# A change to a kernel

A Trainium2 kernel in Tile. Each change is traced through the code before it is run; then its result is given, and at the end why.

## The inputs

From the reference program:

~~~python
D_MODEL = 1024
BATCH = 1
SEQ = 512
DEPTH = 2
HEAD_DIM = 64
ATT_HEADS = 6
CONV_GROUPS = 4
RWKV_HEADS = 6
ATT_W = ATT_HEADS * HEAD_DIM
CONV_W = CONV_GROUPS * HEAD_DIM
RWKV_W = RWKV_HEADS * HEAD_DIM
D_MIX = ATT_W + CONV_W + RWKV_W
DIFF_HALF = HEAD_DIM // 2
CONV_K = 3
DECAY_LORA = 64
ICLR_LORA = 64
GATE_LORA = 128
RWKV_SPLITS = (RWKV_W, RWKV_W, RWKV_W, DECAY_LORA, ICLR_LORA, GATE_LORA)
RWKV_COLS = 3 * RWKV_W + DECAY_LORA + ICLR_LORA + GATE_LORA
N_IN = 3 * ATT_W + 3 * CONV_W + RWKV_COLS
D_FF = 4 * D_MODEL
Q_BLOCK = 128
NORM_EPS = 1e-6
GN_EPS = 64e-5
kernel_name = 'hymba_diffattn_shortconv_rwkv7'
_drawn_inputs = setup_inputs
def setup_inputs(seed: int = 0) -> dict:
    key = jax.random.key(seed)
    ks = iter(jax.random.split(key, 32))
    f32 = jnp.float32
    nrm = lambda shape, scale: jax.random.normal(next(ks), shape, f32) * scale
    uni = lambda shape: jax.random.uniform(next(ks), shape, f32)
    L = DEPTH
    return {
        'x': nrm((BATCH, SEQ, D_MODEL), 1.0),
        'norm_mix_g': 1.0 + nrm((L, D_MODEL), 0.02),
        'w_in': nrm((L, D_MODEL, N_IN), D_MODEL ** -0.5),
        'lam_q1': nrm((L, DIFF_HALF), 0.1),
        'lam_k1': nrm((L, DIFF_HALF), 0.1),
        'lam_q2': nrm((L, DIFF_HALF), 0.1),
        'lam_k2': nrm((L, DIFF_HALF), 0.1),
        'subln_g': 1.0 + nrm((L, HEAD_DIM), 0.02),
        'conv_w': nrm((L, CONV_K, CONV_W), CONV_K ** -0.5),
        'shift_mu': uni((L, RWKV_COLS)),
        'rwkv_w0': -6.0 + 5.0 * uni((L, RWKV_W)),
        'rwkv_w_up': nrm((L, DECAY_LORA, RWKV_W), 0.1 * DECAY_LORA ** -0.5),
        'rwkv_a0': nrm((L, RWKV_W), 0.1),
        'rwkv_a_up': nrm((L, ICLR_LORA, RWKV_W), 0.5 * ICLR_LORA ** -0.5),
        'rwkv_g_up': nrm((L, GATE_LORA, RWKV_W), GATE_LORA ** -0.5),
        'rwkv_k_k': 0.85 + nrm((L, RWKV_W), 0.02),
        'rwkv_k_a': 1.0 + nrm((L, RWKV_W), 0.02),
        'rwkv_r_k': nrm((L, RWKV_HEADS, HEAD_DIM), 0.1),
        'lnx_g': 1.0 + nrm((L, RWKV_W), 0.02),
        'lnx_b': nrm((L, RWKV_W), 0.02),
        'w_out': nrm((L, D_MIX, D_MODEL), D_MIX ** -0.5),
        'norm_mlp_g': 1.0 + nrm((L, D_MODEL), 0.02),
        'w_mlp_up': nrm((L, D_MODEL, D_FF), D_MODEL ** -0.5),
        'w_mlp_down': nrm((L, D_FF, D_MODEL), D_FF ** -0.5),
        'final_norm_g': 1.0 + nrm((D_MODEL,), 0.02),
    }
def setup_inputs(seed=0):
    import zlib
    import numpy as np
    out = dict(_drawn_inputs(seed))
    spreads = {}
    factors = {'lam_q1': 4.0,
     'subln_g': 4.887,
     'rwkv_w_up': 8.0,
     'rwkv_a0': 3.852,
     'rwkv_k_k': 5.642,
     'rwkv_k_a': 6.025,
     'lnx_g': 8.0,
     'lnx_b': 7.828,
     'final_norm_g': 2.87}
    for name, (base, spread) in spreads.items():
        noise = np.random.default_rng([zlib.crc32(name.encode()), seed]).standard_normal(out[name].shape)
        drawn = base * np.exp(spread * noise) if base else spread * noise
        out[name] = __import__('jax').numpy.asarray(drawn.astype(out[name].dtype))
    for name, factor in factors.items():
        out[name] = (out[name] * factor).astype(out[name].dtype)
    return out
~~~

## The kernel

This version passes the check below. Parts that the changes do not touch are left out, as marked.

~~~python
import math
from contextlib import ExitStack
import numpy as np
import concourse.bass as bass
import concourse.tile as tile
from concourse import mybir
from concourse._compat import with_exitstack
F32 = mybir.dt.float32
F32R = mybir.dt.float32r
BF16 = mybir.dt.bfloat16
I32 = mybir.dt.int32
U8 = mybir.dt.uint8
AF = mybir.ActivationFunctionType
ALU = mybir.AluOpType
AX = mybir.AxisListType
PSUM = bass.MemoryType.PSUM
L = 2
D = 1024
S = 512
P = 128
NK = D // P
NB = S // P
C = 64
NCH = S // C
HD = 64
ATT_H = 6
EPS = 1e-6
GN_EPS = 64e-5
DECAY = math.exp(-0.5)
N_KG = 4
NG_IN = 26
NG_OUT = 8
NG_UP = 32
NG_DN = 32
K_ORD = (0, 5, 3, 1, 6, 4, 2, 7)
OUT_CUT = (4, 8)
PLAN = ((24, 18, 15, 0, 3, 21, 6, 25, 1, 19, 16, 4, 22, 7, 20, 17, 2, 5, 11, 13, 8, 12, 9, 14, 23, 10),
        (24, 18, 25, 15, 0, 6, 3, 21, 19, 1, 16, 11, 4, 7, 22, 2, 20, 17, 5, 9, 13, 12, 8, 23, 14, 10))
HEAD = (24, 18, 15)
MIX = 3
NUP = 3
SIDE = ("xyxyyyxyyxxyyxxxyyyxxxyyyyxxy",
        "xxxxxyxxyyyyyxyxxyyyyyyxyxyyy")
SIDED = [("f", i) for i in range(1, NK)] + [(k, t) for k in "kbcpne" for t in range(3)] + [(k, i) for k in "zy" for i in range(2)]
OWN = (0, 5)
LO = ("xxxxxxyxyxyyyxxxyyyyyxyxxyyyyyyyxxxxyyyyxyyyyxxyxxxyyyyyyyyyyxxxxyyxxxxxxy",
      "xyxyyxxxyyxxyyxyxxyxyyxyyyyyyxxxyyyxyxyyyyyyyxxxxxyyyyyyyyyyxyxyxxxxyyxxyy")
ORDER = (
         "g d10 e w e m w x m w m x m2 x m q m3 w x e m w e m2 x m2 w x m d2 e m3 d3 e m3 q2 m3 d q2 e q e q d5 w2 e w x e x d4 m3 q2 x d2 m2 e m2 e "
         "d m2 q e m2 q m4 e k q m3 e m3 q2 m3 k4 q e k m5 k3 m7 n3 w y m2 w2 m2 x d2 m3 n2 g y m6 k g d k m3 k g2 m k2 m4 g m g m2 w m2 g m2 g x m3 "
         "d g5 m2 g2 m3 A w g m4 g y A2 d m4 A2 m3 g m2 g2 w m y h m6 R g3 d R2 g R m4 w m2 g m g4 y R m3 R d m R m2 A2 m h R2 m w m3 A x d A m2 A m "
         "R m A2 m R3 m2 A2 m2 R3 m w x m A m2 A m5 d m4 R3 w m4 x R2 m4 d m4 g2 R2 w A m A y A7 m2 d m A R4 A5 m11 w y R2 m A2 m d A2 m A m r A2 R r "
         "A m4 A3 m w y R2 r h A3 R9 r d r2 m3 A2 h2 R3 m A m A3 R m2 r A2 m2 r R3 m4 w m A3 m2 R r2 y R m5 A2 r2 R2 d A m A2 r m A m2 A r m3 r3 A B "
         "w y R A B m4 R r d A2 r R3 m3 r A R r B3 r A R2 A h w r2 m2 r2 A2 m4 x d A m r2 A r m2 A3 r m2 A3 r2 m r m S A w m4 S2 y m r m r A2 d r m4 "
         "A3 m r S m w A3 m A2 m2 x m A2 m4 r m d A2 m4 S2 h w m4 A2 S A x h m A2 d r2 m3 r m4 w r2 m4 y A2 m4 A r3 d m4 h S2 r S A w y A2 B2 d m3 r5 "
         "B m A2 r A S B m B A2 S B r4 m2 B m2 A2 r2 S B2 S2 m r B r2 w m2 B R2 S4 R m3 y A d m S m3 A R S2 A2 R A2 R5 m5 R3 w A3 R2 m3 A y R2 A2 m3 "
         "A R2 A2 R m3 R2 m3 d w y R3 m R2 d S R m4 S m2 S R2 m4 S2 B w y d S5 B m3 B s3 m4 A S R m5 S2 w R A S2 B y A m4 s3 R m S d A m2 B2 A m5 B3 "
         "s2 B2 w S4 s T2 s x S s S s m3 B T d B m s B2 T m4 s B m3 s2 S m3 B2 w S m2 s x m B2 m2 S2 B4 m d s B m5 B w T B m3 s S2 m B2 s2 T2 m4 B2 s "
         "m x d B T m2 B3 s2 w m2 T s m2 x m B s B m2 S T B T s T d S m3 B m2 B s B s2 T w C s2 m4 s B C3 T2 B3 m s3 m5 s B2 m C B y m3 R w y s m3 B2 "
         "m2 R3 d2 B T2 S3 s m3 B S T2 m s3 w s m3 B2 S y S R2 C2 B2 C2 m4 s2 d s C T2 C m2 R B C2 S2 B3 s T m C m2 s5 m4 B3 w B s C B y C s4 m3 B m "
         "d B2 m4 B2 s5 B w B2 m2 S m B3 m2 U S2 m4 S B x d B3 m3 B S B S3 w m B m2 B3 m2 B m S4 m3 B2 m4 B S2 w S B m2 S2 B3 y2 S B3 m S d2 m3 B S "
         "U2 m3 S2 m3 U B S3 B2 w S T B S3 B S T m2 T2 m3 B3 S B T B y T B2 d T2 t T2 m5 B m2 C t w m3 t T m2 y C B T C S T2 d m4 S m t3 T4 m3 w m B "
         "m T m2 x t T3 B2 m3 C3 m2 T m2 t2 C w C S m4 V T C2 t2 C2 S d T C m C S t C m3 C2 t2 C m4 t3 m w x C S C3 d m3 C3 t2 m3 t S y C m4 t m d C3 "
         "w m2 t C U t2 m C U C m x C2 d m2 t C3 m3 U m3 t2 w m3 U C2 t2 m7 C4 t2 m x U w m2 C3 d m3 t C t3 x m4 V m V m2 t C2 V t m3 d m3 C w y C m4 "
         "t C m2 d C2 t C m w m2 C m2 t3 m2 C2 T t m2 B2 m4 T4 w m C6 y t d C t T m2 T C2 t m2 y U T C d m2 C2 U T2 t2 C3 t m C3 t C m3 t w m2 C2 m3 "
         "t2 y T C t3 T t2 C2 m d T V S C5 S m2 t m5 t2 C2 m2 w V y m2 o m t m d C T3 V C3 m3 C5 T V2 T m2 T C m T w m2 V o m y m3 C2 T3 d m6 C w T3 "
         "o C2 T2 C T y d m3 T2 C m3 V T2 C m2 C4 m T2 m4 T w T2 C2 y o d T m3 C m3 T4 m6 w y m o m T C m3 C m T d T m3 C m2 w m o m4 y m3 d m4 w T "
         "m4 x o T3 m2 T d m6 T w m2 o T m8 x d m3 w o m2 x m2 i m2 p m3 i d m2 w m4 o p x d i m3 p m4 w m o m3 i m3 y p2 m2 d m4 o m3 w y p m6 p d "
         "m3 w m o m3 x m2 p2 d m5 w m2 o m3 x m p2 m d m5 w m o m5 x p2 m4 i m d m4 o i m2 i w m p m3 i2 m p m2 x m2 i3 N m d w i2 m i2 m6 x N m5 w "
         "x m9 N2 m2 w y m N m34 ",
         "d3 w e x q d e w q y d w m4 x m3 d m q e g m d m2 d q e m w m4 y m2 n d n m n m5 w m n y m n m3 d g m3 g m g m3 g w m4 x m4 d m g m2 g m3 w "
         "g m x g m4 g2 m g d g m3 g3 w m2 g2 x m3 g m6 h m d R g2 m w g4 m R2 m5 g6 m R h2 m5 g y h w m2 d m2 y d h m3 h2 m5 R m3 w x h m6 h R3 m4 d "
         "m w x m R d m3 R m2 R3 m2 R6 m3 w A m2 R2 y m4 A m4 d w R m7 R2 m5 R2 w m4 A2 x y A m4 d2 R6 r R m3 r m2 w m2 R m2 r y m8 d R5 r3 A2 R4 w m "
         "R2 m4 R A2 m3 A r x m2 R m2 A2 w m2 A2 m2 r x m3 r m2 A3 r d m2 r2 m A d r w m A2 r R m3 y r m2 R2 m2 A2 r2 A2 m R2 m d A r m w R r3 A2 R2 "
         "m2 r A2 m2 R2 A x A d r3 m2 A m2 R3 A2 r3 m2 A r m2 A2 r2 A3 w m2 r S A m3 r2 A S2 m4 y A2 d r A r2 m4 S w A m2 A2 y m A2 m2 A2 m d m2 A2 r "
         "m4 A2 w m4 x B m A d A2 m3 A4 B m3 A m w r2 m4 A m r3 m5 A m3 A y d r3 A B2 m w y r S A2 r B S d S r3 m r A m2 S2 A2 r5 A S r m2 A S4 m2 A "
         "S2 r4 R A3 m A2 S m S m R2 A S w A m3 S m S2 R A y A2 m d m R3 m2 A2 m3 R4 m3 A w y m R3 m A2 m R m R2 m A2 d m2 R2 m2 A2 w m R2 A U y m A2 "
         "R m2 A d A3 m2 R3 S A4 S m3 R m R2 A R A S A R m3 A2 w m5 y A2 R m4 d B R A m3 R m B w A S A2 x B d m4 R m3 A2 B S4 B2 s S2 B A2 B2 A2 s R "
         "m A m2 B2 m3 S s w m3 B x A3 m4 B2 d A S R2 s2 S3 s m S R m3 R2 S5 m2 s m2 w m s2 S s m3 s m3 x w m2 A d m2 s m y m A m A B A s m2 d m3 S "
         "B2 w m2 s A S B m2 y B s m4 d S2 m B3 m2 B3 S m2 B s m3 S s2 B2 s m4 B2 w y S2 B s B2 s m2 d m C m2 s2 C w B2 m3 S2 s2 x B2 m2 s B d S2 m2 "
         "C3 m s2 B S m2 B s2 B m B2 S s w S2 s2 B2 m2 s m T s m s B2 m T2 m4 s2 m y d B m3 w B3 T m4 x B3 d m4 B5 m3 s m3 w m2 s2 m T s2 m5 y B m w "
         "y m3 d2 m3 B2 T2 s T3 s5 B m2 B s3 B T10 s B m3 s4 m2 T m s2 C2 m s3 C T B m2 B4 C w y S C2 B2 S m4 C m2 C B2 S2 d C2 B4 C B m2 w y S2 B2 S "
         "B2 m3 B2 S m d B m3 S3 B S m3 w B S3 m3 B S y S m B2 m S3 d B m B4 m2 B S m S m3 T B S2 B2 S B w B2 m2 y d S m S B T2 m B2 m3 B m3 B m3 T2 "
         "S B3 S2 B T w y B T U d T3 B t U2 B3 t T3 m5 t m2 B3 U2 B S T m5 T3 t3 w B S2 m T m2 T x d T2 m4 T t2 m3 t2 m3 w t V m2 t2 m2 x m2 t2 m2 d "
         "t m3 t w m4 B t x m d m t m3 T t2 m4 w t T2 C B2 m2 C m3 x C6 m C5 m2 C m C t d m3 t w C m2 C m t3 C x m2 C2 m2 d C t3 C2 m2 C2 m2 t m2 t C "
         "T w t2 m3 C m C2 T t T m2 t2 m C T2 y C d C m C3 m3 t m C2 U m2 w y m3 C m4 d S C2 m3 S w y U C S2 d C3 T C T C2 m t m2 C m5 t2 C T B t2 m4 "
         "T2 w C m2 t C2 m S t3 C B T3 y d C U t5 C t U m2 V2 m2 U V C2 m2 t2 m2 t C t S C3 t2 m3 C4 t m t S m2 t T w y C4 V2 T2 m3 C3 d m2 w C4 o y "
         "C3 d V m5 T5 C m3 C2 m2 C2 m T C2 T m T m C m4 T2 C w T2 m o C m3 T3 y d m2 w C V2 m y m4 T C T m C2 o m T C4 T C d V m6 C2 m2 T3 C w T3 C2 "
         "V o m y T d T C3 T m5 C2 m3 T2 m C4 m o m3 w m y m3 d m5 w o m2 x m9 d C T m4 w o y C T3 d m3 T C3 m3 T2 m3 o m4 w x m4 d m3 w o m5 p i m2 "
         "y m2 d i m5 o m2 w x m3 i2 p m2 p m5 w d o m3 p m x m3 d m p m2 o m w m2 x m2 p m5 p d m2 w o m3 p m5 x p m3 d w m o m2 y m2 p m2 d m p m5 "
         "w m2 o y m5 p2 d m2 i m4 w o m3 i2 m3 i p m2 i p m4 x i2 N w m3 i5 m2 d m5 x m w y m4 N m4 N m4 N m2 w y m N m33 ")
SLOTS = (
         "cp/rk 010 "
         "cp/ro 010 "
         "cp/rr 10 "
         "cp/rsx 01201201 "
         "cp/ry 010 "
         "cp/ys 010 "
         "dp/dkhi 010 "
         "dp/dklo 010 "
         "dp/dm 010 "
         "dp/dn 010 "
         "dp/dqhi 010 "
         "dp/dqlo 010 "
         "mp/av 012 "
         "mp/dc 010 "
         "mp/ks 010101 "
         "mp/lw 012 "
         "mp/mix 01201210 "
         "mp/mx 012301230123012301230123012301230123012301230123 "
         "mp/oss 010 "
         "mp/pe1 01010010100 "
         "mp/pp 011001100110011001100110011001100110011001100110 "
         "mp/qs 010101 "
         "mp/s0q 010 "
         "mp/sm4 012301230123012301230123 "
         "mp/ta 010101010 "
         "mp/tc 010110 "
         "mp/tp 01234510245245414312051023042345340012002051031024 "
         "mp/tq 010101010101 "
         "mp/ty 010101010 "
         "ps/at 101010101010101010101010101010101010101010101010101010101010101010101010101010101010 "
         "ps/mm 01011101010001010101010101010101010101010 "
         "ps/rp 01233303103210321031230123012301230123231021302130213203131203102310202130123012301230123012301230101320312 "
         "wp/raw 01201201210210210210210210210210210210210210210210210210210210210210210210 "
         "wp/sq 101011010101010 "
         "wp/whi 01201201201201201201201201201201201201201201201201201201201201201201 "
         "wp/wlo 01201201201201201201201201201201201201201201201201201201201201201201 ",
         "cp/rk 010 "
         "cp/ro 010 "
         "cp/rr 01 "
         "cp/rsx 01201201 "
         "cp/ry 010 "
         "cp/ys 010 "
         "dp/dkhi 010 "
         "dp/dklo 010 "
         "dp/dm 010 "
         "dp/dn 010 "
         "dp/dqhi 010 "
         "dp/dqlo 010 "
         "mp/av 012 "
         "mp/dc 010 "
         "mp/ks 010101 "
         "mp/lw 012 "
         "mp/mix 01201021 "
         "mp/mx 012301230123012301230123012301230123012301230123 "
         "mp/oss 010 "
         "mp/pe1 01010101010 "
         "mp/pp 011001100110011001100110011001100110011001100110 "
         "mp/qs 010101 "
         "mp/s0q 010 "
         "mp/sm4 012301230123012301230123 "
         "mp/ta 010101010 "
         "mp/tc 010100 "
         "mp/tp 01234510245325432412450314231435432501423124154130 "
         "mp/tq 010101010101 "
         "mp/ty 010101010 "
         "ps/at 010101010101010101010101010101010101010101010101010101010101010101010101010101010101 "
         "ps/mm 01010100101010101010110101010101010101010101 "
         "ps/rp 10321032103210321023102310231023102021301230123012301230130231203131023012302130120312031203210303120132 "
         "wp/raw 12012012012012010210210210210210210210210210210210210210210210210210210210 "
         "wp/sq 101010101 "
         "wp/whi 01201201201201201201201201201201201201201201201201201201201201201201201201 "
         "wp/wlo 01201201201201202102102102102102102102102102102102102102102102102102102102 ")
NG = NG_IN + NG_OUT + NG_UP + NG_DN
N_ONE = 8
WHOLE = 5
PT = 1
N_TWO = (NG_UP - N_ONE) // 2
MID = tuple(range(N_ONE)) + tuple(N_ONE + i + N_TWO * j for i in range(N_TWO) for j in range(2))
C_GMIX, C_GMLP, C_SUB, C_CONV, C_MU = 0, 8, 16, 17, 23
C_A0, C_KK, C_KA, C_RK, C_LG, C_LB = 34, 37, 40, 43, 46, 49
C_W0 = 52
N_PRM = 55
K_ID, K_RUN, K_GM, K_LV = 0, 128, 256, 384
K_M16 = K_LV + C
K_BO2 = K_M16 + C
N_CST = K_BO2 + 2
K_CENT, K_BONE = N_CST, N_CST + P
K_CAUS = N_CST + 2 * P
def _constants():
    c = np.zeros((P, K_CAUS + S), np.float32)
    i = np.arange(P)
    same = (i[:, None] // C) == (i[None, :] // C)
    c[:, K_ID:K_ID + P] = np.eye(P)
    c[:, K_RUN:K_RUN + P] = (np.arange(S) % C != 0).astype(np.uint8).view(np.float32)
    c[:, K_CENT:K_CENT + P] = np.eye(P) - np.where(same, 1.0 / HD, 0.0)
    c[:, K_BONE:K_BONE + P] = same
    s = (i % C)[:, None]
    t = np.arange(C)[None, :]
    c[:, K_GM:K_GM + C] = s < t
    c[:, K_GM + C:K_GM + 2 * C] = s <= t
    m = 16
    c[:, K_LV:K_LV + C] = (s // (2 * m) == t // (2 * m)) & ((s // m) % 2 == 0) & ((t // m) % 2 == 1)
    c[:, K_M16:K_M16 + C] = s // m == t // m
    c[:, K_CAUS + S - P:K_CAUS + S] = np.where(i[None, :] <= i[:, None], 0.0, -3.0e38)
    c[:, K_BO2] = i < C
    c[:, K_BO2 + 1] = i >= C
    return c
def drive(work, order):
    for run in order.split():
        for _ in range(int(run[1:] or 1)):
            if next(work[run[0]], True) is None:
                raise RuntimeError("a step before what it needs: " + run)
    left = dict(work)
    while left:
        for k in list(left):
            if next(left[k], left) is left:
                del left[k]
class Pool:
    turn, base, table = {}, {}, {}
    def __init__(self, pool, name):
        self.pool, self.name = pool, name
    def tile(self, shape, dtype, tag, name, bufs=1):
        if bufs > 1 and SLOTS[0]:
            key = self.name + "/" + tag
            left = self.table.get(key)
            i = (self.base.get(key, 0) + left.pop() if left else self.turn.get(key, 0)) % bufs
            self.turn[key] = i + 1
            tag, bufs = f"{tag}.{i}", 1
        return self.pool.tile(shape, dtype, tag=tag, bufs=bufs, name=name)
    @classmethod
    def begin(cls, l):
        cls.base = {k: v for k, v in cls.turn.items() if k[:2] != "mp"}
        w = SLOTS[l].split()
        cls.table = {(k if k[:2] != "mp" else f"mp{l}" + k[2:]): [int(c) for c in reversed(v)] for k, v in zip(w[::2], w[1::2])}
    @classmethod
    def end(cls):
        if any(cls.table.values()):
            raise RuntimeError("tiles missing")
        cls.table = {}
@with_exitstack
def tile_trunk(ctx: ExitStack, tc: tile.TileContext, xT, wts, prm_d, cst_d, lora_d, gup_d, lam_d, fin_d, out):
    nc = tc.nc
    act, dve, pool = nc.scalar, nc.vector, nc.gpsimd
    def side(l, k, t):
        return dve if SIDE[l][SIDED.index((k, t))] == "x" else pool
    class Tensor:
        prev = None
        def matmul(self, *a, **k):
            ins = nc.tensor.matmul(*a, **k)
            self.prev = ins.ins
            return ins
        def transpose(self, *a, **k):
            ins = nc.tensor.transpose(*a, **k)
            self.prev = ins.ins
            return ins
    pe = Tensor()
    Pool.turn, Pool.table = {}, {}
    cp = Pool(ctx.enter_context(tc.tile_pool(name="cp", bufs=1)), "cp")
    wp = Pool(ctx.enter_context(tc.tile_pool(name="wp", bufs=2)), "wp")
    ps = Pool(ctx.enter_context(tc.tile_pool(name="ps", bufs=2, space=PSUM)), "ps")
    dp = Pool(ctx.enter_context(tc.tile_pool(name="dp", bufs=2, space=bass.MemoryType.DRAM)), "dp")
    def psum(tag, bufs, name):
        return ps.tile([P, 512], F32, tag=tag, bufs=bufs, name=name)
    prm = [cp.tile([P, N_PRM], F32, tag=f"prm{l}", name=f"prm{l}") for l in range(L)]
    nc.scalar.dma_start(prm[0], prm_d[0])
    x = [cp.tile([P, S], F32, tag=f"x{j}", name=f"x{j}") for j in range(NK)]
    xv = xT.rearrange("(j p) s -> j p s", p=P)
    cst = cp.tile([P, N_CST], F32, tag="cst", name="cst")
    fin = cp.tile([P, NK], F32, tag="fin", name="fin")
    caus = cp.tile([P, S], F32, tag="caus", name="caus")
    ident = cst[:, K_ID:K_ID + P]
    runs = cst[:, K_RUN:K_RUN + P].bitcast(U8)
    exact = cp.tile([P, 2, P], F32R, tag="exact", name="exact")
# ... lines 266 to 268 left out
    fixed = cp.tile([P, 9], F32, tag="ones1", name="ones1")
# ... lines 270 to 273 left out
    rr0 = cp.tile([P, NB], F32, tag="rr", bufs=2, name="rr0")
    WB = 3
    lean = [False]
    spare, turn = [None], [0]
    def weights(g, k0=0, k1=NK, home=None):
        for a in range(k0, k1, 4):
# ... lines 280 to 285 left out
            raw = pool_.tile([P, 4, P], F32, tag=tags[0], bufs=bufs, name=f"raw{g}_{a}")
            nc.sync.dma_start(raw[:, :n].rearrange("p k c -> p (k c)"), wts[g, :, a * P:(a + n) * P])
            if home is None:
                hi, lo = [pool_.tile([P, 4, P], F32R, tag=t, bufs=bufs, name=f"w{p}{g}_{a}") for p, t in zip(("hi", "lo"), tags[1:])]
# ... lines 290 to 295 left out
    def mm3_steps(out_ps, w, acts, n=NK):
        for k, ((whi, wlo), (ahi, alo)) in enumerate(zip(w, acts)):
            pe.matmul(out_ps, whi, ahi, start=(k == 0), stop=False)
            pe.matmul(out_ps, whi, alo, start=False, stop=False)
            pe.matmul(out_ps, wlo, ahi, start=False, stop=(k == n - 1))
            if k % 2 and k < n - 1:
                yield
    def mm3(out_ps, w, acts, n=NK):
        for _ in mm3_steps(out_ps, w, acts, n):
            pass
    def root_steps(y, x, n, add=None):
        if add is None:
            xx = cp.tile([P, 48], F32, tag="rsx", bufs=3, name="rsx")[:, :n]
            yield dve.tensor_scalar(xx, x, 1.0 / D, EPS, ALU.mult, ALU.add)
        else:
            xx = cp.tile([P, 48], F32, tag="rsx", bufs=3, name="rsx")[:, :n]
            yield pool.tensor_tensor(xx, x, add, ALU.add)
        yield pool.tensor_tensor(y, xx, mhalf.to_broadcast([P, n]), ALU.pow)
    nrm = {}
    def norm_tile(j, key):
        if j == 0:
            acc = wp.tile([P, S], F32, tag="acc", bufs=1, name=f"acc{key}")
            nrm[key] = [acc]
            act.activation(acc, x[j], AF.Square)
        else:
            sq = wp.tile([P, S], F32, tag="sq", bufs=2, name=f"sq{key}_{j}")
            act.activation(sq, x[j], AF.Square)
            dve.tensor_tensor(nrm[key][0], nrm[key][0], sq, ALU.add)
    def scaled(j, gcol, key):
        hi = cp.tile([P, S], F32R, tag=f"ahi{j}", name=f"ahi{key}_{j}")
        lo = cp.tile([P, S], F32R, tag=f"alo{j}", name=f"alo{key}_{j}")
        act.activation(hi, x[j], AF.Identity, scale=gcol)
        dve.scalar_tensor_tensor(lo, x[j], gcol, hi.bitcast(F32), ALU.mult, ALU.subtract)
        return hi, lo
    zero = wp.tile([P, S], BF16, tag="sq", bufs=2, name="zero")
# ... lines 331 to 335 left out
    drv = [cp.tile([P, 16], F32, tag=f"drv{l}", name=f"drv{l}") for l in range(L)]
    nlam = cp.tile([P, L], F32, tag="nlam", name="nlam")
    def got(d, k):
        while k not in d:
            yield
        return d[k]
    LATE = 2
    def entry(ready, l):
        for j in range(NK - LATE if l else 0, NK):
            yield from got(ready, ("x", j))
            gcol = prm[l][:, C_GMIX + j:C_GMIX + j + 1]
            hi = cp.tile([P, S], F32R, tag=f"ahi{j}", name=f"ahim{l}_{j}")
            lo = cp.tile([P, S], F32R, tag=f"alo{j}", name=f"alom{l}_{j}")
            acts[j] = (hi, lo)
            yield act.activation(hi, x[j], AF.Identity, scale=gcol)
            yield dve.scalar_tensor_tensor(lo, x[j], gcol, hi.bitcast(F32), ALU.mult, ALU.subtract)
    def entry_norm(ready, l):
        for j in range(NK - LATE if l else 0, NK):
            yield from got(ready, ("x", j))
            if j == 0:
                acc = wp.tile([P, S], F32, tag="acc", bufs=1, name="accm0")
                nrm["m0"] = [acc]
                yield act.activation(acc, x[0], AF.Square)
            else:
                acc = nrm[f"m{l}"][0]
                sq = wp.tile([P, S], F32, tag="sq", bufs=2, name=f"sqm{l}_{j}")
# ... lines 362 to 365 left out
    def constants(ready):
# ... lines 367 to 380 left out
        lsum = cp.tile([P, 12], F32, tag="lsum", name="lsum")[:, :2 * L].rearrange("p (a b) -> p a b", b=2)
        yield dve.tensor_reduce(lsum, lpr, AX.X, ALU.add)
        lexp = cp.tile([P, L, 2], F32, tag="lexp", name="lexp")
# ... lines 384 to 391 left out
    def last_group(fp, wbase, mids):
        g, H = N_KG - 1, S // 2
        mine = mids[8 * g:8 * g + 8]
        acc = wp.tile([P, S], F32, tag="acc", bufs=1, name="accF")
        act.activation(cp.tile([P, NB], F32, tag="rr", bufs=2, name="rrF")[:, :1], ones1, AF.Sqrt)
        def group(j, home=None):
            return weights(wbase + NG_IN + NG_OUT + NG_UP + 8 * g + j, home=home)
        def evac(j, pt, q):
            w = q.stop - q.start
            dve.tensor_tensor(x[j][:, q], pt[:, :w], x[j][:, q], ALU.add)
            sq = acc if j == 0 else wp.tile([P, S], F32, tag="sq", bufs=2, name=f"sqF{q.start}_{j}")[:, q]
            act.activation(sq, x[j][:, q], AF.Square)
            if 0 < j < NK - 1:
                dve.tensor_tensor(acc[:, q], acc[:, q], sq, ALU.add)
            act.activation(x[j][:, q], x[j][:, q], AF.Identity, scale=fin[:, j:j + 1])
            return sq
        eps = cp.tile([P, 12], F32, tag="lsum", name="epsF")[:, :1]
        dve.memset(eps, EPS)
        eye = fp.tile([P, 4, P], F32R, tag="s1", name="eyeF")[:, 0]
        act.copy(eye, ident)
        def norm(half, sq):
# ... lines 413 to 418 left out
            yy, xt = [cp.tile([P, n], F32, tag=k, bufs=b, name=f"{k}F{half}") for k, b, n in (("rr", 2, NB), ("rsx", 3, 48))]
            yy, xx, t = yy[:, :2], xt[:, :2], xt[:, 24:26]
            hi, lo = [fp.tile([P, 4, P], F32R, tag=k, name=f"r{p}F{half}")[:, 0, :2] for p, k in (("hi", "s2"), ("lo", "s3"))]
# ... lines 422 to 436 left out
            rbs = fp.tile([P, H], F32, tag="c0", bufs=2, name=f"rbs{half}")
            act.copy(rbs, rb[-1][:, :H])
            os_ = []
            for j in range(NK):
                o = fp.tile([P, H], F32, tag=("p1", "p5", "u2", "c1")[j // 2], bufs=2, name=f"o{half}_{j}")
# ... lines 442 to 464 left out
        for j in range(WHOLE, NK):
            both = [fp.tile([P, NK, P], F32R, tag=f"t{p}{j - WHOLE}", name=f"f{p}{j}") for p in ("hi", "lo")]
# ... lines 467 to 480 left out
    for l in range(L):
# ... lines 482 to 486 left out
        with ExitStack() as mx:
            mx.enter_context(tc.manual_schedule())
            mp = Pool(mx.enter_context(tc.tile_pool(name=f"mp{l}", bufs=1)), f"mp{l}")
# ... lines 490 to 498 left out
            ad = mp.tile([P, NCH, P], F32, tag="ad", name=f"ad{l}")
            def tmp(name, tag="tp", bufs=6):
                return mp.tile([P, S], F32, tag=tag, bufs=bufs, name=f"{name}_{l}")
# ... lines 502 to 510 left out
            def piece(g, k):
                a = OUT_CUT[0] if k >= OUT_CUT[0] and NG_IN <= g < NG_IN + NG_OUT else k // 4 * 4
                return g, a, int(k > 0) if g in head and a == 0 else 0
            parts = {g: [mp.tile([P, NK, P], F32R, tag=t, bufs=n, name=f"w{s}{g}_s") for s, t, n in zip(("hi", "lo"), tt, nn_)]
                     for g, tt, nn_ in zip(head, (("qs", "ks"), ("ar", "ab"), ("bq", "kq"), ("qs", "ks")), ((2, 2), (1, 1), (1, 1), (2, 2)))}
            def loads():
# ... lines 517 to 524 left out
                for kind, *o in order:
                    if kind == "w":
                        g, a, _, k0, k1 = o
                        if k0 == 0:
                            whole[g, a] = wp.tile([P, 4, P], F32, tag="raw", bufs=WB, name=f"raw{wbase + g}_{a}")
# ... lines 530 to 538 left out
                    else:
                        if l == 0:
                            yield nc.sync.dma_start(cst, cst_d[:, :N_CST])
                            lamr = mp.tile([P, L, 2, 2, 32], F32, tag="nb", name="lamr")
# ... lines 543 to 548 left out
                            ex = wp.tile([P, 2, P], F32, tag="sq", bufs=2, name="ex")
# ... lines 550 to 553 left out
                        lor = mp.tile([P, 2, 384], F32, tag="bk", name=f"lor{l}")
                        ready["lor"] = lor
                        yield nc.sync.dma_start(lor, lora_d[l])
                        gup = mp.tile([P, 384], F32, tag="nn", name=f"gup{l}")
                        ready["gup"] = gup
                        yield nc.sync.dma_start(gup, gup_d[l])
            def wtile(g, a, s):
                if g in parts:
                    return parts[g][s][:, a:a + 4]
                t = ("hi", "lo")[s]
                return wp.tile([P, 4, P], F32R, tag="w" + t, bufs=WB, name=f"w{t}{wbase + g}_{a}")
            def casts():
                whole = {}
                for g, a, _, k0, k1 in pieces:
                    raw = yield from got(raws, (g, a, k0))
                    if k0 == 0:
                        whole[g, a] = wtile(g, a, 0)
                    hi = his[g, a, k0] = whole[g, a]
                    yield act.copy(hi[:, k0:k1], raw[:, k0:k1])
            def rests(which):
                whole = {}
                for i, (g, a, n, k0, k1) in enumerate(pieces):
                    eng = dve if g in head or LO[l][i - len(first)] == "x" else pool
                    if eng is which:
                        raw = yield from got(raws, (g, a, k0))
                        hi = yield from got(his, (g, a, k0))
                        if k0 == 0:
                            whole[g, a] = wtile(g, a, 1)
                        lo = los[g, a, k0] = whole[g, a]
                        yield eng.tensor_tensor(lo[:, k0:k1], raw[:, k0:k1], hi[:, k0:k1].bitcast(F32), ALU.subtract)
            def passes(out_ps, g, k, operand, first, last):
                at = piece(g, k)
                whi = (yield from got(his, at))[:, k - at[1]]
                ahi, alo = operand
                yield pe.matmul(out_ps, whi, ahi, start=first, stop=False)
                yield pe.matmul(out_ps, whi, alo, start=False, stop=False)
                wlo = (yield from got(los, at))[:, k - at[1]]
                if last:
                    pjs[(g, k) if NG_IN <= g < NG_IN + NG_OUT else g] = out_ps
                yield pe.matmul(out_ps, wlo, ahi, start=False, stop=last)
# ... lines 594 to 615 left out
            def outputs():
                for k0, k1, j in cuts:
                    pt = yield from got(pjs, (NG_IN + j, k1 - 1))
                    if k1 == NK:
                        ready["mixed", j] = True
                    yield dve.tensor_tensor(x[j], pt, x[j], ALU.add)
            def squares():
                for j in range(NK):
                    yield from got(ready, ("mixed", j))
                    yield from norm_steps_of(j, f"f{l}")
            def inputs():
                for j in range(NK):
                    yield from got(ready, ("mixed", j))
                    gcol = pr[:, C_GMLP + j:C_GMLP + j + 1]
                    hi = cp.tile([P, S], F32R, tag=f"ahi{j}", name=f"ahif{l}_{j}")
                    lo = cp.tile([P, S], F32R, tag=f"alo{j}", name=f"alof{l}_{j}")
                    inner[j] = (hi, lo)
                    yield act.activation(hi, x[j], AF.Identity, scale=gcol)
                    yield dve.scalar_tensor_tensor(lo, x[j], gcol, hi.bitcast(F32), ALU.mult, ALU.subtract)
            def norm_steps_of(j, key):
                if j == 0:
                    acc = wp.tile([P, S], F32, tag="acc", bufs=1, name=f"acc{key}")
                    nrm[key] = [acc]
                    yield act.activation(acc, x[j], AF.Square)
                else:
                    sq = wp.tile([P, S], F32, tag="sq", bufs=2, name=f"sq{key}_{j}")
                    yield act.activation(sq, x[j], AF.Square)
                    if j == NK - 1:
                        nrm["all" + key] = True
                    yield side(l, "f", j).tensor_tensor(nrm[key][0], nrm[key][0], sq, ALU.add)
            def inner_norm():
# ... lines 647 to 652 left out
                r = cp.tile([P, NB], F32, tag="rr", bufs=2, name=f"rr{key}")
# ... lines 654 to 658 left out
                rs = cp.tile([P, S], F32, tag="rs", bufs=1, name=f"rs{key}")
                nrm["rs"] = rs
                yield act.copy(rs, rb)
            def norm():
# ... lines 663 to 669 left out
                r = cp.tile([P, NB], F32, tag="rr", bufs=2, name=f"rr{key}")
# ... lines 671 to 676 left out
                rs = cp.tile([P, S], F32, tag="rs", bufs=1, name=f"rs{key}")
                ready["rs"] = rs
                yield act.copy(rs, rb)
            def shifted(g, n, out, name):
                pt = yield from got(pjs, g)
                rs = yield from got(ready, "rs")
                p = mp.tile([P, S + 1], F32, tag="pe1", bufs=2, name=f"p{name}_{l}")
                yield dve.tensor_tensor(p[:, 1:], pt, rs, ALU.mult)
                yield pool.memset(p[:, 0:1], 0.0)
                d = tmp(f"d{name}")
                yield from got(ready, "drv")
                yield act.activation(d, p[:, 1:], AF.Identity, scale=dr[:, n:n + 1])
                yield dve.scalar_tensor_tensor(out, p[:, :S], pr[:, C_MU + n:C_MU + n + 1], d, ALU.mult, ALU.add)
            def rates():
# ... lines 691 to 696 left out
                r = lambda name: mp.tile([P, S], F32R, tag="tp", bufs=6, name=f"{name}{l}")
# ... lines 698 to 705 left out
                ww, wl, wa, wb = [mp.tile([P, 384], F32R, tag=t, name=f"l{t}{l}") for t in ("kt", "vt", "x16", "ee")]
# ... lines 707 to 711 left out
                for t in range(3):
# ... lines 713 to 716 left out
                    w = mp.tile([P, S], F32, tag="lw", bufs=3, name=f"lw{l}_{t}")
                    lw[t] = w
                    yield dve.tensor_tensor_scan(w, runs, pw, 0.0, ALU.mult, ALU.add)
                for t in range(3):
# ... lines 721 to 723 left out
                    a = mp.tile([P, S], F32, tag="av", bufs=3, name=f"av{l}_{t}")
                    av[t] = a
                    yield act.activation(a, pa, AF.Sigmoid, bias=pr[:, C_A0 + t:C_A0 + t + 1])
            def gate():
                raw = yield from got(ready, "gup")
                gup = [mp.tile([P, 384], F32R, tag="gu" + p, name=f"gu{p}{l}") for p in "hl"]
# ... lines 730 to 735 left out
                sgd = [mp.tile([P, S], F32R, tag="sg" + p, name=f"sg{p}{l}") for p in "hl"]
# ... lines 737 to 739 left out
            def mix_out(j, src):
                home, key = (mp, "own") if j in OWN else (cp, "a")
                hi = home.tile([P, S], F32R, tag=f"{key}hi{j}", name=f"mhi{l}_{j}")
                lo = home.tile([P, S], F32R, tag=f"{key}lo{j}", name=f"mlo{l}_{j}")
                mixed[j] = (hi, lo)
                yield act.copy(hi, src)
                yield dve.tensor_tensor(lo, src, hi.bitcast(F32), ALU.subtract)
            def head_stat(prod, key):
                pt = psum("rp", 4, f"phs{key}")
                for b in range(NB):
                    ins = pe.matmul(pt[:, 2 * b:2 * b + 2], prod[:, b * P:(b + 1) * P], bo2, start=True, stop=True)
                yield ins
                return pt[:, :2 * NB]
            HF = (slice(0, C), slice(C, P))
            c3 = lambda ap: ap.rearrange("p (c s) -> p c s", s=C)
            QUADS = [(b, h, q) for b in range(NB) for h, q in ((0, 0), (0, 1), (1, 1), (1, 0))]
            X = lambda h, q: HF[q ^ h]
            def across(out, pt):
                yield act.copy(out[:, :, 0], pt[:, :, 0])
                for q in range(2):
                    yield act.copy(out[HF[q], :, 1], pt[HF[1 - q], :, 1])
            m16 = cst[:, K_M16:K_M16 + C]
            B = 16
            def rwkv_pair(t):
# ... lines 764 to 771 left out
                r2 = cp.tile([P, 3 * NB], F32, tag="rk", bufs=2, name=f"rk{n}")
# ... lines 773 to 778 left out
                dx = mp.tile([P, NCH, C + 1], F32, tag="dx", name=f"dx{n}")
# ... lines 780 to 783 left out
                dc = mp.tile([P, NCH], F32, tag="dc", bufs=2, name=f"dc{n}")
# ... lines 785 to 787 left out
                yield act.activation(t1, a, AF.Identity, scale=pr[:, C_KA + t:C_KA + t + 1], bias=dr[:, 11 + t:12 + t])
                k2 = tmp(f"k2{t}")
                yield side(l, "k", t).tensor_tensor(k2, zk, t1, ALU.mult)
                kkn = tmp(f"kkn{t}")
                yield act.activation(kkn, zk, AF.Identity, scale=kcol)
                bb = tmp(f"bb{t}")
                yield side(l, "b", t).tensor_tensor(bb, kkn, a, ALU.mult)
                ar = mp.tile([P, 2, NCH, C], F32, tag="ar", name=f"ar{n}")
                bk = mp.tile([P, 2, NCH, C], F32, tag="bk", name=f"bk{n}")
                yield dve.scalar_tensor_tensor(ar[:, 0], c3(kkn), -1.0, dx[:, :, :C], ALU.mult, ALU.mult)
                yield side(l, "c", t).tensor_tensor(bk[:, 0], c3(bb), c3(di), ALU.mult)
                yield dve.tensor_tensor(ar[:, 1], c3(zr), dx[:, :, 1:], ALU.mult)
                yield dve.tensor_tensor(bk[:, 1], c3(k2), c3(di), ALU.mult)
                nn = mp.tile([P, 2 * NB, C], F32, tag="nn", name=f"nn{n}")
                bq = mp.tile([P, NB, 2, 2, C], F32, tag="bq", name=f"bq{n}")
                kq = mp.tile([P, NB, 2, 2, C], F32, tag="kq", name=f"kq{n}")
# ... lines 804 to 830 left out
                ab = mp.tile([P, NB, 2, 2, C], F32, tag="ab", name=f"ab{n}")
                kt = mp.tile([P, NB, P], F32, tag="kt", name=f"kt{n}")
                vt = mp.tile([P, NB, P], F32, tag="vt", name=f"vt{n}")
                b4 = lambda ap: ap.rearrange("p (b h s) -> p b h s", h=2, s=C)
                def turned(name, src):
                    pt = psum("rp", 4, f"{name}{n}")
                    for b in range(NB):
                        ins = pe.transpose(pt[:, b * P:(b + 1) * P], src(b), ident)
                    yield ins
                    return pt
                two = lambda ap, b: ap[:, 2 * b:2 * b + 2].rearrange("p c s -> p (c s)")
                k4 = lambda ap: ap.rearrange("p b (h s) -> p b h s", h=2)
                pt = yield from turned("pk", lambda b: two(bk[:, 1], b))
                yield from across(k4(kt), b4(pt))
                pt = yield from turned("pb_", lambda b: two(bk[:, 0], b))
                yield from across(bq[:, :, :, 0], b4(pt))
                pt = yield from turned("pa_", lambda b: two(ar[:, 0], b))
                yield dve.tensor_copy(ab[:, :, :, 0], b4(pt))
                pd = tmp(f"pd{t}")
                yield dve.scalar_tensor_tensor(pd, zr, pr[:, C_RK + t:C_RK + t + 1], k2, ALU.mult, ALU.mult)
                phi = mp.tile([P, S], F32R, tag="ty", bufs=2, name=f"pd{n}hi")
                yield act.copy(phi, pd)
                plo = mp.tile([P, S], F32R, tag="ty", bufs=2, name=f"pd{n}lo")
# ... lines 854 to 860 left out
                bon = mp.tile([P, S], F32, tag="bon", name=f"bon{n}")
# ... lines 862 to 865 left out
                yield ins
                yield from across(k4(vt), b4(pt))
                hd = lambda ap, b, h, q: ap[X(h, q), b, h * C:(h + 1) * C]
                pbv = [psum("rp", 4, f"pbv{n}_{h}") for h in range(2)]
# ... lines 870 to 875 left out
                zw = mp.tile([P, 2 * NB, 2, C], F32, tag="bk", name=f"zw{n}")
# ... lines 877 to 900 left out
                db = mp.tile([P, NCH, C], F32, tag="rt", name=f"db{n}")
                ptq = mp.tile([P, NCH, C], F32, tag="yi", name=f"pt{n}")
# ... lines 903 to 913 left out
                st = mp.tile([P, NCH, C], F32, tag="nn", name=f"st{n}")
# ... lines 915 to 939 left out
                ysum = mp.tile([P, NB, 2, C], F32, tag="tp", bufs=6, name=f"ysum{n}")
# ... lines 941 to 949 left out
                st_ = cp.tile([P, 2 * NB], F32, tag="ys", bufs=2, name=f"ys{n}")
                yield dve.tensor_reduce(st_, ysq.rearrange("p (i f) -> p i f", f=HD), AX.X, ALU.add)
                ry = cp.tile([P, 2 * NB], F32, tag="ry", bufs=2, name=f"ry{n}")
# ... lines 953 to 966 left out
            def rwkv_inverse(t):
                n = f"{l}_{t}"
                nn = yield from got(ready, ("nn", t))
                nm = mp.tile([P, 2 * NB, C], F32, tag="ee", name=f"nm{n}")
                yield side(l, "n", t).tensor_tensor(nm, nn, m16.unsqueeze(1).to_broadcast([P, 2 * NB, C]), ALU.mult)
                nd = mp.tile([P, 2 * NB, B], F32, tag="nd", name=f"nd{n}")
                yield dve.tensor_reduce(nd, nm.rearrange("p c (i s) -> p c s i", s=B), AX.X, ALU.add)
                dn = dp.tile([NCH, P, B], F32, tag="dn", bufs=2, name=f"dn{n}")
                yield nc.sync.dma_start(dn.rearrange("c p s -> p c s"), nd)
                nb = mp.tile([C, B, B], F32, tag="nb", name=f"nb{n}")
                yield nc.sync.dma_start(nb, dn.rearrange("c (i r) s -> (c i) r s", r=B))
                xb = mp.tile([C, B, B], F32, tag="xb", name=f"xb{n}")
                yield pool.memset(xb, 0.0)
                yield pool.memset(xb.rearrange("p r s -> p (r s)")[:, 0::B + 1], 1.0)
                for k in range(B - 1, 0, -1):
                    m = B - k
                    tt = mp.tile([C, B * B // 4], F32, tag="tt", name=f"tt{n}_{k}")
# ... lines 984 to 987 left out
                dm = dp.tile([NCH, P, B], F32, tag="dm", bufs=2, name=f"dm{n}")
                yield nc.sync.dma_start(dm.rearrange("c (i r) s -> (c i) r s", r=B), xb)
                xd = mp.tile([P, 2 * NB, B], F32, tag="nd", name=f"xd{n}")
                yield nc.sync.dma_start(xd, dm.rearrange("c p s -> p c s"))
                N8 = 2 * NB
                x16 = mp.tile([P, N8, C], F32, tag="x16", name=f"x16_{n}")
# ... lines 994 to 997 left out
                xs = mp.tile([P, NB, C], F32, tag="nb", name=f"xs{n}")
# ... lines 999 to 1008 left out
                ee = mp.tile([P, N8, C], F32, tag="ee", name=f"ee{n}")
                yield side(l, "e", t).tensor_tensor(ee, nn, lv, ALU.mult)
                yi = mp.tile([P, N8, C], F32, tag="yi", name=f"yi{n}")
# ... lines 1012 to 1017 left out
                rt = mp.tile([P, N8, C], F32, tag="rt", name=f"rt{n}")
# ... lines 1019 to 1028 left out
                yj = mp.tile([P, N8, C], F32, tag="yi", name=f"yj{n}")
                yield dve.transpose(flat(yj), flat(x16))
                H = C // 2
                UU = [(slice(q * C, q * C + H), slice(q * C + H, (q + 1) * C)) for q in range(2)]
# ... lines 1033 to 1040 left out
                rt2 = mp.tile([P, N8, H], F32, tag="rt", name=f"rt2{n}")
# ... lines 1042 to 1058 left out
            def conv(i):
                def part(g, name):
                    pt = yield from got(pjs, g)
                    rs = yield from got(ready, "rs")
                    r = tmp(f"{name}{i}", "tc", 2)
                    yield dve.tensor_tensor(r, pt, rs, ALU.mult)
                    return r
                cc = yield from part(11 + i, "cc")
                uu = yield from part(13 + i, "uu")
                z = mp.tile([P, S + 2], F32, tag="cz", bufs=1, name=f"cz{l}_{i}")
# ... lines 1069 to 1078 left out
            def att_pair(t):
                n = f"{l}_{t}"
                qk = []
                for i, nm in enumerate("qk"):
# ... lines 1083 to 1089 left out
                    hi = mp.tile([P, S], F32R, tag="tq", bufs=2, name=f"{nm}hi{n}")
                    yield act.copy(hi, f)
                    lo = mp.tile([P, S], F32R, tag="tq", bufs=2, name=f"{nm}lo{n}")
                    yield dve.tensor_tensor(lo, f, hi.bitcast(F32), ALU.subtract)
                    ds = []
                    for src, part in ((hi, "hi"), (lo, "lo")):
                        d = dp.tile([2, 2, 32, S], F32, tag=f"d{nm}{part}", bufs=2, name=f"d{nm}{part}{n}")
# ... lines 1097 to 1099 left out
                def stacked(h):
                    r = []
                    for i, nm in enumerate("qk"):
                        f = mp.tile([96, 2, S], F32R, tag=f"{nm}s", bufs=2, name=f"{nm}s{n}_{h}")
                        for g, part in enumerate(((0, 0, 1), (0, 1, 0))[i]):
                            yield nc.sync.dma_start(f[32 * g:32 * g + 32].bitcast(F32), qk[i][part][h].rearrange("e p s -> p e s"))
                        r.append(f)
                    return r
# ... lines 1108 to 1111 left out
                v = mp.tile([P, NB, P], F32, tag="v", name=f"v{n}")
# ... lines 1113 to 1117 left out
                ot = mp.tile([P, NB, P], F32, tag="ot", name=f"ot{n}")
                oss = mp.tile([P, 2 * NB], F32, tag="oss", bufs=2, name=f"oss{n}")
                osq = mp.tile([P, HD], F32, tag="osq", name=f"osq{n}")
                s0q = mp.tile([P, 2 * NB], F32, tag="s0q", bufs=2, name=f"s0q{n}")
                for h in range(2):
# ... lines 1123 to 1126 left out
                    for b in range(NB):
                        nk = (b + 1) * P
                        sm = mp.tile([P, 4], F32, tag="sm4", bufs=4, name=f"sm{n}_{h}_{b}")
# ... lines 1130 to 1136 left out
                        for e in range(2):
                            p_ = mp.tile([P, S], F32, tag="pp", bufs=2, name=f"pp{n}_{h}_{b}_{e}")
                            mxx = mp.tile([P, 1], F32, tag="mx", bufs=4, name=f"mx{n}_{h}_{b}_{e}")
# ... lines 1140 to 1158 left out
                        if b == 0:
                            pT = mp.tile([P, NB * (NB + 1) // 2, P], F32, tag="pT", bufs=PT, name=f"pT{n}_{h}")
# ... lines 1161 to 1174 left out
                ro = cp.tile([P, 2 * NB], F32, tag="ro", bufs=2, name=f"ro{n}")
# ... lines 1176 to 1201 left out
        with ExitStack() as mx:
            fp = mx.enter_context(tc.tile_pool(name=f"fp{l}", bufs=1))
            spare[0] = fp
            RING = 10
            H = S // 2
            mids = []
            rs = nrm["rs"]
            def kept(m):
                i = len(mids)
                hi = fp.tile([P, S], F32R, tag="mh", bufs=RING, name=f"mh{l}_{i}")
                lo = fp.tile([P, S], F32R, tag="ml", bufs=RING, name=f"ml{l}_{i}")
                act.copy(hi, m)
                pool.tensor_tensor(lo, m, hi.bitcast(F32), ALU.subtract)
                mids.append((hi, lo))
            def square(cs, name):
                r = fp.tile([P, S], F32, tag="r", bufs=2, name=f"r{name}")
                for i, c in enumerate(cs):
                    q = slice(i * H, i * H + c.shape[1])
                    dve.scalar_tensor_tensor(r[:, q], c, 0.0, rs[:, q], ALU.max, ALU.mult)
                m = fp.tile([P, S], F32, tag="m", bufs=3, name=f"m{name}")
                act.activation(m, r, AF.Square)
                kept(m)
            def up(i):
                if i < NUP:
                    pt = ups[i]
                else:
                    pt = psum("rp", 4, f"up{l}_{i}")
                    mm3(pt, weights(wbase + NG_IN + NG_OUT + i), acts)
                square([pt], f"{l}_{i}")
            bn, th = {}, {}
            none = cp.tile([P, NB], F32, tag="rr", bufs=2, name=f"none{l}")[:, :1]
            dve.tensor_scalar(none, rs[:, :1], 0.0, None, ALU.is_lt)
            def by_gain(j):
                if j == 0:
                    fp.tile([P, 8], F32, tag="pad0", name=f"pad0_{l}")
                bn[j] = fp.tile([P, 2, H], F32, tag="shi" if j < 4 else "slo", bufs=5, name=f"bn{l}_{j}")
                if j == 4:
                    fp.tile([P, 24], F32, tag="pad1", name=f"pad1_{l}")
                act.activation(bn[j].rearrange("p a s -> p (a s)"), x[j], AF.Identity, scale=pr[:, C_GMLP + j:C_GMLP + j + 1],
                               bias=none)
            def blocks(k):
                b1, b2 = bn[k], bn[k + 4]
                t = [fp.tile([P, 2, H], F32, tag=f"s{2 * (k % 2) + i + 1}", name=f"t{l}_{k}_{i}") for i in range(2)]
                dve.tensor_tensor(t[0][:, 0], b1[:, 1], b1[:, 0], ALU.subtract)
                dve.tensor_tensor(t[0][:, 1], b2[:, 1], t[0][:, 0], ALU.subtract)
                dve.tensor_tensor(t[1][:, 0], b2[:, 1], b1[:, 1], ALU.subtract)
                dve.tensor_tensor(t[1][:, 1], b2[:, 0], t[0][:, 1], ALU.subtract)
                hi, lo = th[k] = [fp.tile([P, 4, H], F32R, tag=f"t{p}{k}", name=f"t{p}{l}_{k}") for p in ("hi", "lo")]
                for i in range(2):
                    u = slice(2 * i, 2 * i + 2)
                    act.copy(hi[:, u], t[i])
                    dve.tensor_tensor(lo[:, u], t[i], hi[:, u].bitcast(F32), ALU.subtract)
            def two(i0, i1):
                n = f"{l}_{i0}"
                wg = wbase + NG_IN + NG_OUT
                def raw(i, a):
                    t = fp.tile([P, 4, P], F32, tag="sraw", bufs=6, name=f"raw{n}_{i}_{a}")
                    nc.sync.dma_start(t.rearrange("p k c -> p (k c)"), wts[wg + i, :, a * P:(a + 4) * P])
                    return t
                def both(src, name):
                    hi, lo = [fp.tile([P, 4, P], F32R, tag=f"s{p}", bufs=5, name=f"s{p}{n}_{name}") for p in ("hi", "lo")]
                    act.copy(hi, src)
                    dve.tensor_tensor(lo, src, hi.bitcast(F32), ALU.subtract)
                    return hi, lo
                def sum_(name, a, b, op):
                    t = fp.tile([P, 4, P], F32, tag=name, name=f"{name}{n}")
                    dve.tensor_tensor(t, a, b, op)
                    return t
                def small(name):
                    return fp.tile([P, H], F32, tag=name, bufs=2, name=f"{name}{n}")
                def product(pt, w, moving, first=True):
                    whi, wlo = w
                    for k in range(4):
                        ahi, alo = moving(k)
                        pe.matmul(pt, whi[:, k], ahi, start=(first and k == 0), stop=False, skip_group_check=True)
                        pe.matmul(pt, whi[:, k], alo, start=False, stop=False, skip_group_check=True)
                        pe.matmul(pt, wlo[:, k], ahi, start=False, stop=(k == 3), skip_group_check=True)
# ... lines 1279 to 1282 left out
                c0 = fp.tile([P, S], F32, tag="c0", bufs=2, name=f"c0{n}")
# ... lines 1284 to 1311 left out
            def down(h, js):
                g, k0 = h // 2, 4 * (h % 2)
                for j in js:
                    pt = psum("mm", 2, f"dn{l}_{h}_{j}")
                    mm3(pt, weights(wbase + NG_IN + NG_OUT + NG_UP + 8 * g + j, k0, k0 + 4), mids[4 * h:4 * h + 4], 4)
                    dve.tensor_tensor(x[j], pt, x[j], ALU.add)
                    if h == 2 * N_KG - 1 and j < NK - LATE:
                        norm_tile(j, f"m{l + 1}")
# ... lines 1320 to 1341 left out
def _cols(v):
    return np.ascontiguousarray(v.reshape(-1, P).T)
def _layout(inputs):
    a = {k: np.asarray(v) for k, v in inputs.items()}
    xT = np.ascontiguousarray(a["x"].reshape(S, D).T)
    def groups(w):
        k, n = w.shape
        return w.reshape(k // P, P, n // P, P).transpose(2, 1, 0, 3)
# ... lines 1350 to 1362 left out
    for l in range(L):
        prm[l, :, C_GMIX:C_GMIX + 8] = _cols(a["norm_mix_g"][l])
        prm[l, :, C_GMLP:C_GMLP + 8] = _cols(a["norm_mlp_g"][l])
        prm[l, :, C_SUB] = np.tile(a["subln_g"][l], 2)
# ... lines 1367 to 1372 left out
        lora[l, :, 0] = np.tile(a["rwkv_w_up"][l], (2, 1))
        lora[l, :, 1] = np.tile(a["rwkv_a_up"][l], (2, 1))
# ... lines 1375 to 1386 left out
def kernel(**inputs):
    import concourse.bacc as _bacc
    from concourse.bass_utils import run_bass_kernel_spmd as _run
    arrays = _layout(inputs)
    nc = _bacc.Bacc("TRN2", target_bir_lowering=False, num_devices=1, dynamic_dma_scratch_size=1024)
    args = [nc.dram_tensor(n, a.shape, mybir.dt.from_np(a.dtype), kind="ExternalInput").ap() for n, a in arrays.items()]
    args.append(nc.dram_tensor("outT", (D, S), F32, kind="ExternalOutput").ap())
    with tile.TileContext(nc) as tc:
        tile_trunk(tc, *args)
    r = _run(nc, [arrays], core_ids=[0])
    got = r.results[0]["outT"]
    return np.ascontiguousarray(got.T).reshape(1, S, D)
~~~

## The check

Each version is built for the chip and then run in the instruction-level simulator with its race detector on. The run must end, and the outputs must be finite and agree with the reference within bounds. A version can fail by a data race, a semaphore race, a deadlock, NaN or inf, wrong values, a read of memory that it has not written, or a refusal by the build. The simulator fills memory that was never written with NaN and refuses most reads of bytes that still belong to an earlier tile. Tile gives a tile its slot at its first write; tiles of one tag take their slots in the order in which the code first writes them, while other ready work may be reordered; a deadlock over slots is found when the kernel is built. The race detector takes semaphore waits and drains, with what follows from them, as order. Queue order serves between TensorE's matmuls and transposes, except in the row-tile case below; on another engine it does not order a compute instruction's write after an earlier compute instruction's read, whatever the distance. It also counts as data races, when nothing orders them, two engines on one PSUM bank and 32-partition quadrant, reads included; two matmuls from different row tiles of one tiling mode into one bank and quadrant; and two Pool instructions in which different Q7 cores both read or both write the same 16 partitions, the cores being counted from each operand's start partition. A wait on an engine's compute instruction covers its earlier compute instructions. Most reads of SBUF or PSUM bytes last written under another tensor's name are refused, padding included.

## Change 1, to the kernel above

~~~diff
--- before.py
+++ after.py
@@ -46,8 +46,8 @@
 LO = ("xxxxxxyxyxyyyxxxyyyyyxyxxyyyyyyyxxxxyyyyxyyyyxxyxxxyyyyyyyyyyxxxxyyxxxxxxy",
       "xyxyyxxxyyxxyyxyxxyxyyxyyyyyyxxxyyyxyxyyyyyyyxxxxxyyyyyyyyyyxyxyxxxxyyxxyy")
 ORDER = (
-         "g d10 e w e m w x m w m x m2 x m q m3 w x e m w e m2 x m2 w x m d2 e m3 d3 e m3 q2 m3 d q2 e q e q d5 w2 e w x e x d4 m3 q2 x d2 m2 e m2 e "
-         "d m2 q e m2 q m4 e k q m3 e m3 q2 m3 k4 q e k m5 k3 m7 n3 w y m2 w2 m2 x d2 m3 n2 g y m6 k g d k m3 k g2 m k2 m4 g m g m2 w m2 g m2 g x m3 "
+         "g d10 e w e m w x m w m x m2 x m e m3 w e x m3 w x m2 w x m d2 e m3 d3 e q e m3 e q2 m3 d6 w e x e q w x w x e d4 m3 e q3 d2 m2 q m2 e "
+         "d m2 e q m2 q m4 e k q m3 e m3 q2 m3 k4 q2 k m5 k3 m7 n3 w y m2 w2 m2 x d2 m3 n2 g y m6 k g d k m3 k g2 m k2 m4 g m g m2 w m2 g m2 g x m3 "
          "d g5 m2 g2 m3 A w g m4 g y A2 d m4 A2 m3 g m2 g2 w m y h m6 R g3 d R2 g R m4 w m2 g m g4 y R m3 R d m R m2 A2 m h R2 m w m3 A x d A m2 A m "
          "R m A2 m R3 m2 A2 m2 R3 m w x m A m2 A m5 d m4 R3 w m4 x R2 m4 d m4 g2 R2 w A m A y A7 m2 d m A R4 A5 m11 w y R2 m A2 m d A2 m A m r A2 R r "
          "A m4 A3 m w y R2 r h A3 R9 r d r2 m3 A2 h2 R3 m A m A3 R m2 r A2 m2 r R3 m4 w m A3 m2 R r2 y R m5 A2 r2 R2 d A m A2 r m A m2 A r m3 r3 A B "
~~~

### Trace

1. One hunk, in `ORDER[0]`, rewriting its first two runs. Letters `e`, `q`, `w`, `x`, `d`, `m` and `k` are moved relative to each other; `SIDE`, `LO`, `SLOTS` and all generators stay. The map from letters to generators is in left-out lines. Possibly touched: `ahi{j}`/`alo{j}`, `wp/raw`, `wp/sq`, and what `drive` finds ready.

2. Are totals kept? First run, before: d 27, e 12, w 9, x 9, q 9, m 31. After: d 27, e 13, w 9, x 9, q 8, m 31. Second run: e goes 4 to 3, q goes 6 to 7. Totals over both are e 16 and q 15. `entry` at l=0 yields 2 × 8 = 16; `entry_norm` yields 1 + 2 × 7 = 15. So e is `entry`, q is `entry_norm`. By the same fit w is `casts`, x is `rests(dve)`, d is `loads`, k is `constants`, m the matmul passes. No step is lost.

3. Does a pass run before its operand is written? The head fits three groups per k, nine passes each. m1 to m9 (k=0) need e1, e2, w1 to w3 and x1 to x3: unchanged up to m6, and m7 to m9 follow all of them. m10 to m12 need e3, e4, w4, x4: the new text has `e m3 w e x m3`, so all come first. m15 needs x5 and m18 needs x6: present. m20 needs e6: `d3 e q e m3` gives e7 by then. m28 needs e7 and m29 needs e8: both are earlier. m37 needs e10, w7, x7: earlier. This closes.

4. Does e ask for x tiles not loaded? e7 (j=3) moves from after d16 to after d15, and e11 (j=5) from d27 to d21. A `None` would raise in `drive`. The load order is left out. By d10 the six first head pieces are in (w6 precedes d11), leaving four loads, which fits x0 to x3. By d21 there is room for nine head pieces, eight x tiles and four more. Likely satisfied, not proved.

5. Raw slots: `wp/raw` has three. A reload of a slot needs the earlier x step. x4 to x6 still precede d11; x7 to x9 precede d22. No hazard.

6. `wp/sq` is shared by `zero`, the q tiles (j=1 to 7, first written at q2, q4, q6, q8, q10, q12, q14) and by `ex`, allocated inside `loads`. `Pool.tile` pops the slot by allocation order, so a changed interleave changes who gets which slot. `zero` took slot 0, so base is 1, and `101011010...` gives real slots 0,1,0,1,0,0,1,0...

7. Where is `ex` in the passing order? q positions there: q2, q3 at d15; q4 to q7 at d16; q8 at d25; q10 after d28; k1 after q11; q12 next. Slots of allocations 5 and 6 are both 0, so allocation 4, in slot 1, spans them and is freed before allocation 7. With `ex` fourth, j4 and j5 take slot 0, k1 reads `ex`, and j6 (q12) takes slot 1 right after k1. It fits exactly. `ex` first would put j2 on its slot; second would put j3 on it; fifth would put j5 on it before k1. So `ex` is loaded in d17 to d25.

8. New order by the same count: q1 to q3 at d15; d16 to d21; q4 (j=2); d22 to d25; q5, q6 (j=3), q7; d26, d27; q8 (j=4); then q9, q10 (j=5), k1. With `ex` in d17 to d25, it is now second or third, never fourth.

9. Follow both. If `ex` is third: j1 slot 0, j2 slot 1, `ex` slot 0, j3 slot 1, j4 slot 0. q8 writes j4's square into slot 0 while `ex` is unread, as k1 comes later in the second run. If `ex` is second: it holds slot 1, j2 takes 0, and j3 at q6 takes slot 1, again before k1.

10. The tag is `sq.0` or `sq.1` with `bufs` 1, so the new square waits for the release of `ex`, and that release depends on a reader which the code issues later. Under `manual_schedule` the order is the code's. The Activation write of the square waits for the `ex` reader in `constants`, and that reader is placed behind it. That is a cycle over a slot, found at the build. The body of `constants` is partly left out; that k reads `ex` rests on the recorded slots.

11. Weighing: step 4's readiness question is only possible and likely closes; the operand order closes. The slot table for `wp/sq` left unchanged while `ex` moves ahead of j3 is the strong fault. The forecast is a deadlock over the `sq` slot when the kernel is built.

Verdict before the run: it deadlocks (chance of passing: 14 in 100).

### Result

The version deadlocked.

~~~text
DeadlockException: Deadlock detected!
Tile sqm0_4_240 (needed by I-241, InstActivation from kernel.py::362) is waiting for a slot of tag 'sq.0' of pool 'wp' (bufs=1); all of that tag's slots are held by ex_219.
Tile raw3_4_326 (needed by I-327, InstDMACopy from kernel.py::532) is waiting for a slot of tag 'raw.1' of pool 'wp' (bufs=1); all of that tag's slots are held by raw0_4_236.
If the tiles on a line above must be live at the same time, raise bufs= for their tag or give some of them another tag.
  line 1394, in kernel: with tile.TileContext(nc) as tc:
~~~

## Trying a fix

Steps 8 to 10 found this, in the `ex` third case: `ex_219` holds `sq.0` when `sqm0_4_240` (`I-241`) needs it before `k1`. The `raw.1` line is likely stalled behind it. `SLOTS[0]` must put j4 and j5 in slot 1.

~~~diff
--- before.py
+++ after.py
@@ -124,5 +124,5 @@
          "ps/rp 01233303103210321031230123012301230123231021302130213203131203102310202130123012301230123012301230101320312 "
          "wp/raw 01201201210210210210210210210210210210210210210210210210210210210210210210 "
-         "wp/sq 101011010101010 "
+         "wp/sq 101000010101010 "
          "wp/whi 01201201201201201201201201201201201201201201201201201201201201201201 "
          "wp/wlo 01201201201201201201201201201201201201201201201201201201201201201201 ",
~~~

With base 1 the slots become 0, 1, 0, 1, 1, 1, 1, 0: j1, j2, `ex`, j3, j4, j5, j6, j7. Each square in slot 1 follows the add of the one before it, and slot 0 is next written at q14, after `k1`. The table keeps 15 digits and its tail, so the base of layer 1 stays. The trace reached line 1394, so `drive` found its steps ready. A later hidden slot or DMA fault remains a small risk. Chance of passing: 90 in 100.

The patched version passed the check.

The run confirms that the new `wp/sq` digits end the deadlock and that no second fault lay behind it; the patched version was not run on a chip. The patch cures the fault and keeps the changed `ORDER` whole. It gives up the alternation of slots: j2 to j6 all use slot 1, so each square waits for the add before it. Slot 0 would likely serve j6 too, since `k1` precedes q12. That `k1` is the last reader of `ex` rests on left-out lines.

## Why change 1 failed

`Pool.tile` hands out recorded slots in allocation order, and a slot's new writer waits for every use of the tile before it. Under `manual_schedule` those uses that stand on the writer's own engine have to be issued first. The rule comes from the code and the message. Before the change `ex` was fourth, in slot 1, and j=4 and j=5 both used slot 0; slot 1 was next asked for by j=6 at q12, after k1.

On a chip. The build stops while the instructions are being ordered, so no program exists and nothing reaches a chip.

The trace in hindsight. The forecast of a deadlock was right. Steps 8 and 9 decided it: the branch "If `ex` is third" predicts the pair that the message names. The result settles which branch holds; with q4 before d22 and q6 after d25, `ex` is loaded in d22 to d25.

Step 3 has one slip, "m37 needs e10, w7, x7". By its own count m37 needs e9 and w7, m38 needs e10 and m39 needs x7; the ordering holds either way.

Step 4's readiness doubt is closed: `drive` raised nothing. Step 10's reader of `ex` lies in the left-out part of `constants`; its place was inferred from the slot table, and the pass of the patched version agrees with it.

To carry over. When a hand-written issue order is permuted while a recorded slot table stays fixed, list the allocations of each shared tag in the new order, one-off tiles such as `ex` included. Then check that every use of each slot's previous holder is issued before its next writer.
